# A change to a kernel

A Trainium2 kernel in raw Bass. Each change is traced through the code before it is run; then its result is given, and at the end why.

## The inputs

From the reference program:

~~~python
D_MODEL = 1024
BATCH = 1
SEQ = 256
DEPTH = 2
N_MIXERS = 2
D_FF = 4 * D_MODEL
NORM_EPS = 1e-6
GLA_HEADS = 4
GLA_DK = D_MODEL // 2 // GLA_HEADS
GLA_DV = D_MODEL // GLA_HEADS
GLA_GATE_RANK = 16
GLA_TAU = 16.0
GLA_CHUNK = 64
GLA_IN = 2 * GLA_HEADS * GLA_DK + 2 * D_MODEL + GLA_GATE_RANK
DIFF_HEADS = 8
DIFF_DH = D_MODEL // DIFF_HEADS // 2
DIFF_DV = 2 * DIFF_DH
DIFF_IN = 3 * D_MODEL
ROPE_THETA = 500000.0
ROPE_DIM = DIFF_DH // 4
Q_BLOCK = 128
N_GLA = (DEPTH + 1) // 2
N_DIFF = DEPTH // 2
EPS = 1e-6
BLOCK = 128
RET_HEADS = D_MODEL // 256
RET_DK = 256
RET_DV = 2 * RET_DK
RET_QK = RET_HEADS * RET_DK
RET_V = RET_HEADS * RET_DV
RET_IN = 2 * RET_QK + 2 * RET_V
ROPE_BASE = 10000.0
SB_HEADS = D_MODEL // 64
SB_DH = 64
SB_IN = 3 * SB_HEADS * SB_DH
D_FF_2 = 2816
CONV_W = 3
_drawn_inputs = setup_inputs
def setup_inputs(seed=0):
    out = dict(first_inputs(seed))
    for name, value in second_inputs(seed + 1).items():
        if name != "x":
            out[name + "_2"] = value
    return out
def setup_inputs(seed=0):
    import zlib
    import numpy as np
    out = dict(_drawn_inputs(seed))
    spreads = {}
    factors = {'gla_b_a': 3.28,
     'gla_b_r': 8.0,
     'gla_norm_g': 3.488,
     'diff_subln_g': 3.161,
     'sb_norm_2': 5.107,
     'ffn_norm_2': 3.095,
     'ffn_conv_b_2': 3.135,
     'final_norm_2': 2.82}
    for name, (base, spread) in spreads.items():
        noise = np.random.default_rng([zlib.crc32(name.encode()), seed]).standard_normal(out[name].shape)
        drawn = base * np.exp(spread * noise) if base else spread * noise
        out[name] = __import__('jax').numpy.asarray(drawn.astype(out[name].dtype))
    for name, factor in factors.items():
        out[name] = (out[name] * factor).astype(out[name].dtype)
    return out
~~~

## The kernel

This version passes the check below. Parts that the changes do not touch are left out, as marked.

~~~python
import math
import numpy as np
import concourse.bass as bass
from concourse import mybir
from contextlib import ExitStack
P = 128
T = 256
TT = T // P
D = 1024
KT = D // P
DEPTH = 2
F_MLP = 4 * D
EPS = 1e-6
GH_, GDK, GDV, GCH = 4, 128, 256, 64
GRANK, GTAU = 16, 16.0
# ... lines 16 to 20 left out
FT = F_FFN // P
# ... lines 22 to 24 left out
LAMBDA_INIT = 0.8 - 0.6 * math.exp(-0.3)
NEG = -2.0 ** 100
ROUND = 1.5 * 2.0 ** 23
TURN = (6.28125, 0.0019350051879882812, 3.0199159819e-07)
PI32 = 3.1415925
UNITS = F_MLP // 256
MLP_UNROLL, MLP_BODIES = 4, 3
GROUPS = FT // 2
C_GV, C_GQ, C_GK, C_GR, C_GO = 0, 4, 6, 8, 12
C_M0 = 16
C_DQ = C_M0 + 2 * UNITS
C_DK, C_DV, C_DO = C_DQ + 4, C_DQ + 8, C_DQ + 12
C_M1 = C_DQ + 16
C_RQ = C_M1 + 2 * UNITS
C_RK, C_RV, C_RG, C_RO = C_RQ + 4, C_RQ + 8, C_RQ + 16, C_RQ + 24
C_F0 = C_RQ + 32
C_SQ = C_F0 + 3 * GROUPS
C_SK, C_SV, C_SO = C_SQ + 4, C_SQ + 8, C_SQ + 12
C_F1 = C_SQ + 16
NCHUNK = C_F1 + 3 * GROUPS
SH_T, SC_T, GA_T, SH_C, SC_C, GA_C = range(6)
ADA_PARTS = 6 * DEPTH
ADA_STEPS = ADA_PARTS * KT
ADA_RING = 4
# ... lines 49 to 60 left out
S_CAUS = S_SCAN + T
S_SBM = S_CAUS + 2 * P
S_NU = S_SBM + P
S_NO = S_NU + P
S_INVF = S_NO + P
S_ONE = S_INVF + ROPE_DIM // 2
S_HALF = S_ONE + 1
NSHP = S_HALF + 8
# ... lines 69 to 76 left out
def build(nc, x_d, pos_d, stream_d, ada_d, cols_d, shp_d, retc_d, wa_d, wa2_d, br_d, gng_d, lam_d, sub_d,
# ... lines 78 to 83 left out
    with ctx:
# ... lines 85 to 99 left out
        shp = sb("shp", [P, NSHP])
# ... lines 101 to 106 left out
        lamc = sb("lamc", [P, 4])
        rope = sb("rope", [P, 2, TT, ROPE_DIM // 2])
        posi = sb("posi", [P, TT], i32)
# ... lines 110 to 112 left out
        stat = sb("stat", [P, 2, 16])
# ... lines 114 to 130 left out
        g_wa = at("g_wa", 5120, [KT * GRANK])
        g_wah = at("g_wah", 5248, [KT * GRANK], f32r)
# ... lines 133 to 163 left out
        ang = at("ang", 10752, [4, TT, 8])
# ... lines 165 to 186 left out
        ada_in = [sem(f"ada_in{i}") for i in range(ADA_RING)]
        ada_more = [sem(f"ada_more{i}") for i in range(ADA_RING)]
# ... lines 189 to 195 left out
        shp_in = sem("shp_in")
        x_in = sem("x_in")
        small_in = sem("small_in")
# ... lines 199 to 220 left out
        wah_done = sem("wah_done")
# ... lines 222 to 224 left out
        z_done = sem("z_done")
# ... lines 226 to 279 left out
        ang_done = sem("ang_done")
        rope_done = sem("rope_done")
        lam_sum = sem("lam_sum")
        lam_exp = sem("lam_exp")
# ... lines 284 to 289 left out
        (TR_N0, TR_GO, TR_N1, TR_N2, TR_DO, TR_N3, TR_N4, TR_RA, TR_RB, TR_N5, TR_N6, TR_N7) = range(12)
# ... lines 291 to 311 left out
        def ffn_chunk(c0, g, part):
            if part == 2:
                return c0 + 3 * GROUPS - 1 if g == GROUPS - 1 else ffn_chunk(c0, g + 1, 1) + 1
# ... lines 315 to 320 left out
            k = ap.shape[1]
            return ap.rearrange("p (o k) -> p o k", o=1).to_broadcast([P, n, k])
# ... lines 323 to 330 stand in the diff
                    if part:
# ... lines 332 to 337 stand in the diff
                sp.dma_start(raw[:, c, :], stream_d[c * P:(c + 1) * P, :]).then_inc(raw_in[c], 16)
            with sp.Fori(1, NCHUNK // NSLOT) as i:
                for s in range(NSLOT):
                    sp.wait_ge(lo_done[s], i)
                    sp.dma_start(raw[:, s, :], stream_d[bass.ds((i * NSLOT + s) * P, P), :]).then_inc(raw_in[s], 16)
            for c in range(NCHUNK - NCHUNK % NSLOT, NCHUNK):
                s, v = slot_visit(c)
                sp.wait_ge(lo_done[s], v)
                sp.dma_start(raw[:, s, :], stream_d[c * P:(c + 1) * P, :]).then_inc(raw_in[s], 16)
            for t in range(TT):
                sp.wait_ge(fin_done, 1 + t)
                sp.dma_start(out_d[t * P:(t + 1) * P, :], xn[:, t, :]).then_inc(out_in, 16)
            sp.wait_ge(out_in, 16 * TT)
        @block.gpsimd
        def _(pool):
            pc = Count(pool_chain)
            for dst, src in ((posi[:, :], pos_d), (lamv[:, :], lam_d), (gng[:, :], gng_d), (sub[:, :], sub_d),
                             (g_wa[:, :], wa_d), (g_w2[0:GRANK, :], wa2_d), (row[:, :], br_d)):
                pool.dma_start(dst, src).then_inc(small_in, 16)
# ... lines 357 to 364 left out
            def ada_load(s):
                pool.wait_ge(ada_step, s - ADA_RING + 1)
                pool.dma_start(ada[:, s % ADA_RING, :], ada_d[s * P:(s + 1) * P, :]).then_inc(ada_more[s % ADA_RING], 16)
            pool.wait_ge(shp_in, 16)
# ... lines 369 to 374 left out
            for s in range(2 * KT + ADA_RING, 5 * KT):
                ada_load(s)
            for h in range(GH_):
                pool.wait_ge(gsq_done, 2 * h + 2)
                inverse_rms(stat[:, 1, 2 * h:2 * h + 2], stat[:, 0, 2 * h:2 * h + 2], 2, GDV).then_inc(grs_done, 1)
            norm(1)
            with pool.Fori(0, MLP_BODIES) as i:
                for k in range(KT):
                    pool.wait_ge(ada_step, i * KT + (5 * KT + k - ADA_RING + 1))
                    pool.dma_start(ada[:, k % ADA_RING, :], ada_d[bass.ds((i * KT + (5 * KT + k)) * P, P), :])\
                        .then_inc(ada_more[k % ADA_RING], 16)
            norm(2)
            for s in range(8 * KT, 11 * KT + ADA_RING):
                ada_load(s)
            for h in range(DH_):
                pool.wait_ge(do_act, h + 1)
                inverse_rms(stat[:, 1, 2 * h:2 * h + 2], stat[:, 0, 2 * h:2 * h + 2], 2, DDV).then_inc(drs, 1)
            for s in range(11 * KT + ADA_RING, ADA_STEPS):
                ada_load(s)
            norm(3)
            pool.wait_ge(ada_step, ADA_STEPS)
            pool.dma_start(retc[:, :], retc_d).then_inc(retc_in, 16)
            pool.wait_ge(ada_mm, ADA_PARTS)
# ... lines 398 to 401 left out
            for h in range(RH_):
                pool.wait_ge(rsq, 2 * h + 2)
                inverse_rms(stat[:, 1, 2 * h:2 * h + 2], stat[:, 0, 2 * h:2 * h + 2], 2, RDV).then_inc(rrs, 1)
# ... lines 405 to 407 left out
        def _(act):
            ac = Count(act_chain)
            def hi(c):
                if not isinstance(c, tuple) and c >= NCHUNK:
                    return
                s, v = slot_visit(c)
                act.wait_ge(raw_in[s], v * 16 + 16)
                if isinstance(c, tuple) or v:
                    act.wait_ge(used[s], v)
                act.activation(w_hi[:, s, :], raw[:, s, :], ACT.Copy).then_inc(hi_done[s], 1)
# ... lines 418 to 439 left out
            def split_stage(stage, dst):
                for b in range(4):
                    act.wait_ge(tr_done, 4 * stage + b + 1)
                    act.activation(dst[:, 2 * b:2 * b + 2, :].rearrange("p k t -> p (k t)"), ps[:, 4 + b, :],
                                   ACT.Copy).then_inc(hh_done, 1)
            def read_y(y, dst, scale=1.0, func=ACT.Copy):
# ... lines 446 to 449 left out
            def gate_row(g):
                act.wait_ge(gate_mm, g + 1)
                for j in range(2):
                    last = act.activation(row[:, j * 512:(j + 1) * 512], ps[:, 6 + j, :], ACT.Copy, scale=-1.0)
                last.then_inc(gate_done, 1)
            act.wait_ge(cols_in, 16)
# ... lines 456 to 470 stand in the diff
            hi(0)
            act.wait_ge(gsc_done, 1)
            norm_rows(TR_N0, lambda kt: gsc[:, kt:kt + 1], lambda kt: mod[:, SH_T * KT + kt:SH_T * KT + kt + 1])
            for c in range(1, NSLOT):
                hi(c)
            act.wait_ge(abs_done, 1)
            ac.inc(act.activation(g_t[:, :, :], g_t[:, :, :], ACT.Exp, scale=-1.0))
            act.wait_ge(act_chain, ac.n)
            act.activation(g_t[:, :, :], g_t[:, :, :], ACT.Ln, bias=shp[:, S_ONE:S_ONE + 1]).then_inc(ln_done, 1)
            hi(C_GV + 4)
            hi(C_GV + 5)
# ... lines 482 to 486 left out
            act.activation(g_es[:, :, :], g_t[:, :, :], ACT.Exp, scale=1.0 / GTAU).then_inc(eb_done, 1)
# ... lines 488 to 491 left out
            for b in range(2):
                act.wait_ge(kt_mm, b + 1)
                act.activation(g_kst[:, 2 * b:2 * b + 2, :, :].rearrange("p h t k -> p (h t k)"), ps[:, 6 + b, :],
                               ACT.Copy).then_inc(kst_done, 1)
# ... lines 496 to 501 left out
            for h in range(GH_):
                act.wait_ge(go_mm, h + 1)
                for t in range(TT):
                    k = 2 * h + t
                    act.activation(h_hi[:, k, :], ps[:, h, t * GDV:(t + 1) * GDV], ACT.Square,
                                   accum_out=stat[:, 0, k:k + 1]).then_inc(gsq_done, 1)
# ... lines 508 to 546 left out
            def d_features(dst, n):
                for b in range(4):
                    act.wait_ge(dtr, n + b + 1)
                    act.activation(dst[:, 2 * b:2 * b + 2, :].rearrange("p k t -> p (k t)"), ps[:, 4 + b, :],
                                   ACT.Copy).then_inc(dtr_act, 1)
            for c in range(C_DQ, C_DQ + 3):
                hi(c + 4)
            read_y(Y_DQ, d_q, DDH ** -0.5)
            for c in range(C_DQ + 3, C_DK + 3):
                hi(c + 4)
            read_y(Y_DK, d_k)
            hi(C_DK + 7)
            d_features(d_qt, 0)
            hi(C_DV + 4)
# ... lines 561 to 568 stand in the diff
                for i in range(2):
                    for t, first, n in ((1, 0, 2 * P), (0, 2 * P, P)):
                        k = 2 * i + t
                        last = act.activation(d_p[:, r, i, first:first + n], ps[:, d_bank(h) + i, first:first + n],
                                              ACT.Exp, bias=d_st[:, r, 0, k:k + 1], accum_out=d_st[:, r, 1, k:k + 1])
                last.then_inc(ds_exp, 1)
            def d_out(h):
                act.wait_ge(do_mm, h + 1)
                out = ps[:, 0, (h % 2) * T:(h % 2 + 1) * T].rearrange("p (t k) -> p t k", t=TT)
                for t in range(TT):
                    act.activation(h_lo[:, 2 * (h % 2) + t, 0:DDV], out[:, t, :], ACT.Square,
                                   accum_out=stat[:, 0, 2 * h + t:2 * h + t + 1])
# ... lines 581 to 586 stand in the diff
                    act.wait_ge(da_done, h + 1)
                    d_exp(h + 3)
            split_stage(TR_DO, h_hi)
            for c in range(C_DO, C_DO + 3):
                hi(c + 4)
            gate_row(2)
            act.wait_ge(gsc_done, 4)
            norm(3, X_DIFF, TR_N3, C_DO + 7, lambda kt: gsc[:, 3 * KT + kt:3 * KT + kt + 1],
# ... lines 595 to 597 left out
            norm(5, X_FG, TR_N4, C_RQ + 3, lambda kt: cols[:, COL_RET + kt:COL_RET + kt + 1], None)
# ... lines 599 to 611 left out
            for k in range(TT * RH_):
                act.wait_ge(ro_mm, k + 1)
                junk = (h_hi if k < 4 else h_lo)[:, 2 * (k % 4):2 * (k % 4) + 2, :].rearrange("p k t -> p (k t)")
                act.activation(junk, ps[:, k % 4, :], ACT.Square, accum_out=stat[:, 0, k:k + 1]).then_inc(rsq, 1)
# ... lines 616 to 620 left out
            def ffn(layer, c0):
                def last_tap(g, value):
                    G = GROUPS * layer + g
                    act.wait_ge(*multiplied(ffn_chunk(c0, g, value)))
                    if g >= 2:
                        act.wait_ge(hid_done, 2 * UNITS + G - 1)
# ... lines 627 to 633 left out
                for g in range(GROUPS):
                    last_tap(g, 0)
                    hi(c)
                    act.wait_ge(cg_dve, GROUPS * layer + g + 1)
# ... lines 638 to 641 left out
                    if g:
                        hi(c)
                        c += 1
            ffn(0, C_F0)
            norm(7, X_F0, TR_N6, C_SQ + 3, lambda kt: cols[:, COL_SB + kt:COL_SB + kt + 1], None)
            for n in range(2 * KT // 2):
                act.wait_ge(*multiplied(C_SQ + n))
                dst, m = (s_q, n) if n < 4 else (s_k, n - 4)
                act.activation(dst[:, 2 * m:2 * m + 2, :].rearrange("p k t -> p (k t)"), ps[:, 4 + n % 4, :], ACT.Copy,
                               scale=SDH ** -0.5 if n < 4 else 1.0).then_inc(c_act, 1)
                hi(C_SQ + n + 4)
# ... lines 653 to 659 stand in the diff
                ln = s_b[:, p % 3, 0, :, :]
                if p >= 3:
# ... lines 662 to 664 left out
                ac.inc(act.activation(ln, ln, ACT.Exp, scale=-1.0))
                act.wait_ge(act_chain, ac.n)
                act.activation(ln, ln, ACT.Ln, bias=shp[:, S_ONE:S_ONE + 1]).then_inc(sln, 1)
            def s_exp(p):
                act.wait_ge(e_mm, p + 1)
                act.activation(s_b[:, p % 3, 0, :, :], ps[:, s_bank(p):s_bank(p) + 2, 0:3 * P], ACT.Exp)\
                    .then_inc(sexp, 1)
            def s_out(p):
                act.wait_ge(so_mm, p + 1)
# ... lines 674 to 679 stand in the diff
                    s_out(p - 1)
# ... lines 681 to 683 left out
            for c in range(C_SO, C_SO + 3):
                hi(c + 4)
            norm(8, X_SB, TR_N7, C_SO + 7, lambda kt: cols[:, COL_FFN + KT + kt:COL_FFN + KT + kt + 1], None)
# ... lines 687 to 689 left out
        def _(dve):
            dc = Count(dve_chain)
            def link(instruction):
                dc.inc(instruction)
                dve.wait_ge(dve_chain, dc.n)
            def lo(c):
                if not isinstance(c, tuple) and c >= NCHUNK:
                    return
                s, v = slot_visit(c)
                dve.wait_ge(hi_done[s], v + 1)
                dve.tensor_tensor(w_lo[:, s, :], raw[:, s, :], w_hi[:, s, :].bitcast(f32), ALU.subtract)\
                    .then_inc(lo_done[s], 1)
# ... lines 702 to 711 left out
            def steps(first, n):
                for s in range(first, first + n):
                    if s % KT == 0:
                        dve.wait_ge(ada_mm, s // KT)
                    add_step(s, s % KT, s % ADA_RING, ada_more, 16 * ((s - 2 * KT) // ADA_RING + 1))
            def finish_part(p, bank):
                dve.wait_ge(ada_mm, p + 1)
                dve.tensor_tensor(mod[:, p * KT:(p + 1) * KT], ps[:, bank, 0:KT],
                                  cols[:, COL_ADAB + p * KT:COL_ADAB + (p + 1) * KT], ALU.add).then_inc(mod_done, 1)
# ... lines 721 to 744 left out
            def split_stage(stage, dst, src_hi):
                for b in range(4):
                    dve.wait_ge(hh_done, 4 * stage + b + 1)
                    dve.tensor_tensor(dst[:, 2 * b:2 * b + 2, :].rearrange("p k t -> p (k t)"), ps[:, 4 + b, :],
                                      src_hi[:, 2 * b:2 * b + 2, :].rearrange("p k t -> p (k t)").bitcast(f32),
                                      ALU.subtract).then_inc(hl_done, 1)
            def make_diag(p):
                dve.wait_ge(mod_done, p + 1)
                for kt in range(KT):
                    last = dve.tensor_scalar(diag[:, kt, :], ident, mod[:, p * KT + kt:p * KT + kt + 1], None, ALU.mult)
                last.then_inc(diag_done, 1)
            def add_gated(y, g):
                dve.wait_ge(gate_done, g + 1)
                for b in range(4):
# ... lines 759 to 762 left out
                    dve.tensor_tensor(x[:, b // 2, half], x[:, b // 2, half], xn[:, b // 2, half], ALU.add)\
# ... lines 764 to 812 stand in the diff
            for h in range(GH_):
                last = dve.tensor_scalar(g_z[:, h, :], ps[:, 6 + h // 2, (h % 2) * T:(h % 2 + 1) * T],
                                         cols[:, COL_BA + h:COL_BA + h + 1], None, ALU.add)
            last.then_inc(z_done, 1)
            dve.wait_ge(z_done, 1)
# ... lines 818 to 821 left out
            link(dve.tensor_scalar(g_z[:, :, :], g_z[:, :, :], 0.0, None, ALU.min))
# ... lines 823 to 836 left out
            steps(2 * KT + 4, 4)
            dve.wait_ge(eb_done, 1)
            dve.wait_ge(qzero, 1)
            for n in range(2):
                dve.wait_ge(*multiplied(C_GQ + n))
                for f in range(2):
# ... lines 843 to 845 left out
                    for c in range(2):
                        last = dve.scalar_tensor_tensor(g_q[:, h, :, c, c * GCH:(c + 1) * GCH], src[:, :, c, :],
# ... lines 848 to 856 stand in the diff
                dve.tensor_tensor(flat(g_ki), ps[:, 4 + n, :], flat(g_en), ALU.mult)
                dve.tensor_tensor(flat(g_ks), ps[:, 4 + n, :], flat(g_es), ALU.mult).then_inc(c_dve, 1)
# ... lines 859 to 867 stand in the diff
                                  ps[:, 4 + b, :].rearrange("p (a k) -> p a k", a=4),
                                  bcast(shp[:, S_GLAM:S_GLAM + P], 4), ALU.mult).then_inc(sm_done, 1)
            def state(h):
# ... lines 871 to 875 left out
                link(dve.tensor_copy(st[:, 0, :], kv[0]))
                link(dve.scalar_tensor_tensor(st[:, 1, :], st[:, 0, :], el[:, 4 * h + 1:4 * h + 2], kv[1],
# ... lines 878 to 889 stand in the diff
                dve.tensor_tensor(g_r[:, b // 2, half], ps[:, b, :], row[:, half], ALU.add).then_inc(y_dve, 1)
# ... lines 891 to 894 left out
            link(last)
            for h in range(GH_):
# ... lines 897 to 899 left out
                for t in range(TT):
                    last = dve.scalar_tensor_tensor(g_o[:, t, h * GDV:(h + 1) * GDV], ps[:, h, t * GDV:(t + 1) * GDV],
                                                    stat[:, 1, 2 * h + t:2 * h + t + 1],
# ... lines 903 to 917 stand in the diff
                def unit(u, par):
# ... lines 919 to 922 left out
                    dve.tensor_tensor(hid_lo[:, par, :, :].rearrange("p f t -> p (f t)"), m_sq[:, par, :],
                                      hid_hi[:, par, :, :].rearrange("p f t -> p (f t)").bitcast(f32), ALU.subtract)\
# ... lines 925 to 932 left out
                with dve.Fori(0, MLP_BODIES) as it:
                    for j in range(MLP_UNROLL):
                        unit(it * MLP_UNROLL + (B + 2 + j), j % 2)
                        for q in range(2):
                            c = c0 + 7 + 2 * j + q
                            lo((c % NSLOT, it * 2 + c // NSLOT))
                            if with_ada and j < 2:
                                for k in (4 * j + 2 * q, 4 * j + 2 * q + 1):
                                    if k == 0:
                                        dve.wait_ge(ada_mm, it + 5)
                                    add_step(it * KT + (5 * KT + k), k, k % ADA_RING, ada_more,
                                             it * 32 + 16 * ((3 * KT + k) // ADA_RING + 1))
                    if with_ada:
                        dve.wait_ge(ada_mm, it + 6)
                        dve.tensor_tensor(mod[:, bass.ds(it * KT + 5 * KT, KT)], ps[:, 6, 0:KT],
                                          cols[:, bass.ds(it * KT + (COL_ADAB + 5 * KT), KT)], ALU.add)\
                            .then_inc(mod_done, 1)
                c = c0 + 7 + 2 * MLP_UNROLL * MLP_BODIES
                make_diag(6 * layer + GA_C)
# ... lines 952 to 964 stand in the diff
                x1, x2 = v[:, :, :, 0:8], v[:, :, :, 8:16]
# ... lines 966 to 976 left out
                link(each(ALU.mult, r[3], a1, sin))
                each(ALU.subtract, a1, r[0], r[1])
                each(ALU.add, a2, r[2], r[3]).then_inc(done, 1)
                dve.wait_ge(done, 1)
            for e in range(3):
                lo(C_DQ + e + 4)
                steps(8 * KT + 2 * e, 2)
            lo(C_DQ + 7)
            steps(8 * KT + 6, 2)
            dve.wait_ge(rope_done, 1)
            dve.wait_ge(*(y_read(Y_DQ, 3)))
# ... lines 988 to 1003 stand in the diff
                m = d_st[:, r, 0, :].rearrange("p (i t) -> p i t", i=2)
                dve.tensor_reduce(m[:, :, 1], ps[:, b:b + 2, 0:2 * P], AX, ALU.max, negate=True)
                dve.tensor_reduce(m[:, :, 0], ps[:, b:b + 2, 2 * P:3 * P], AX, ALU.max, negate=True).then_inc(ds_max, 1)
            def d_combine(h):
                r, par = h % 3, h % 2
                dve.wait_ge(ds_exp, h + 1)
                link(dve.reciprocal(d_st[:, r, 2, :], d_st[:, r, 1, :]))
                link(dve.tensor_scalar(d_st[:, r, 2, 2:4], d_st[:, r, 2, 2:4], lamc[:, 0:1], None, ALU.mult))
# ... lines 1012 to 1039 left out
            for h in range(DH_):
                d_transposed(h)
                if h + 1 < DH_:
                    d_combine(h + 1)
                if h + 3 < DH_:
# ... lines 1045 to 1064 stand in the diff
            dve.wait_ge(rstd_done, 5)
            dve.wait_ge(fg_in, 16)
            for t in range(TT):
                dve.scalar_tensor_tensor(x[:, t, :], x[:, t, :], rstd[:, t:t + 1], acc[:, :], ALU.mult, ALU.mult)\
# ... lines 1069 to 1074 stand in the diff
                dst, h = (r_q, n) if n < RH_ else (r_k, n - RH_)
                dve.wait_ge(*multiplied(C_RQ + n))
# ... lines 1077 to 1080 left out
                dve.tensor_tensor(dst[:, 2 * h, :], r_t[:, 0, 0, :], r_t[:, 1, 1, :], ALU.subtract)
                dve.tensor_tensor(dst[:, 2 * h + 1, :], r_t[:, 1, 0, :], r_t[:, 0, 1, :], ALU.add)\
                    .then_inc(rqk_done, 1)
                dve.wait_ge(rqk_done, n + 1)
                lo(C_RQ + n + 4)
# ... lines 1086 to 1093 left out
            for h in range(RH_):
                dve.wait_ge(rrs, h + 1)
                for t in range(TT):
                    k = 2 * h + t
                    g = r_g[:, t, h * RDV:(h + 1) * RDV]
                    dve.scalar_tensor_tensor(g, ps[:, k % 4, :], stat[:, 1, k:k + 1], g, ALU.mult, ALU.mult)\
# ... lines 1100 to 1106 stand in the diff
                    dve.wait_ge(*y_written(y, b))
                    half = slice((b % 2) * 512, (b % 2 + 1) * 512)
                    dve.tensor_tensor(x[:, b // 2, half], x[:, b // 2, half], ps[:, b, :], ALU.add).then_inc(x_done, 1)
# ... lines 1110 to 1115 stand in the diff
                    G = GROUPS * layer + g
                    dve.wait_ge(cv_act if value else cg_act, G + 1)
                    for back in (1, 2):
                        for f in range(2):
# ... lines 1120 to 1122 left out
                            last = dve.scalar_tensor_tensor(v, src, cols[:, k:k + 1], v, ALU.mult, ALU.add)
                        if back == 1:
                            link(last)
                    last.then_inc(cv_dve if value else cg_dve, 1)
                c = c0 + 4
                for g in range(GROUPS):
                    G = GROUPS * layer + g
# ... lines 1130 to 1135 left out
                    link(dve.tensor_tensor(f_p[:, par, :, :], f_cv[:, par, 0, :, :], f_cv[:, par, 1, :, :], ALU.mult))
                    link(dve.tensor_copy(hid_hi[:, par, :, :], f_p[:, par, :, :]))
                    dve.tensor_tensor(hid_lo[:, par, :, :], f_p[:, par, :, :], hid_hi[:, par, :, :].bitcast(f32),
# ... lines 1139 to 1153 stand in the diff
                if p >= 3:
                    dve.wait_ge(e_mm, p - 2)
                dve.scalar_tensor_tensor(s_b[:, p % 3, 1, :, :], ps[:, s_bank(p):s_bank(p) + 2, 0:3 * P], 0.0,
                                         s_b[:, p % 3, 0, :, :], ALU.max, ALU.add).then_inc(spm, 1)
            def s_lo(p):
                dve.wait_ge(so_hi, p + 1)
                dve.tensor_tensor(h_lo[:, p, :], ps[:, so_bank(p), 0:T], h_hi[:, p, :].bitcast(f32), ALU.subtract)\
                    .then_inc(so_lo, 1)
            s_soft(0)
            for p in range(SH_ // 2):
                if p + 1 < SH_ // 2:
# ... lines 1165 to 1176 stand in the diff
            norm_mean(9)
            dve.wait_ge(rstd_done, 10)
# ... lines 1179 to 1183 left out
        def _(pe):
# ... lines 1185 to 1213 left out
            def h_rows(c, i, n, bank_free=None, hb=h_hi, lb=h_lo, fresh=None):
                kt = 2 * (i % 4)
                if fresh is not None:
                    pe.wait_ge(hl_done, 4 * fresh + i % 4 + 1)
                rows(c, lambda k, t: hb[:, kt + k, t * P:(t + 1) * P], lambda k, t: lb[:, kt + k, t * P:(t + 1) * P],
                     i == 0, i == n - 1, bank_free)
            def cols_chunk(c, bank, fresh=None):
                s = chunk_ready(c)
                for f in range(2):
                    out = ps[:, bank, f * T:(f + 1) * T]
                    for kt in range(KT):
                        if fresh is not None and f == 0 and kt % 2 == 0:
                            pe.wait_ge(hl_done, 4 * fresh + kt // 2 + 1)
# ... lines 1227 to 1252 left out
            def sum_part(p, bank):
                pe.wait_ge(ada_step, max(p + 1, 2) * KT)
                if p:
                    pe.wait_ge(mod_done, p)
                for j in range(KT):
                    last = pe.matmul(ps[:, bank, j:j + 1], acc[:, j * P:(j + 1) * P], shp[:, S_ONE:S_ONE + 1],
                                     start=True, stop=True)
                last.then_inc(ada_mm, 1)
            def gate(g):
                pe.wait_ge(diag_done, g + 1)
                for j in range(2):
# ... lines 1264 to 1270 stand in the diff
                pe.wait_ge(ada_in[slot], 16 * ((2 * k + 1) // ADA_RING + 1))
                for j in range(2):
# ... lines 1273 to 1279 stand in the diff
                pe.wait_ge(srow_done, j // 4 + 1)
                last = pe.matmul(ps[:, 1, j:j + 1], srow[0:1, j * P:(j + 1) * P], shp[0:1, S_ONE:S_ONE + 1],
# ... lines 1282 to 1285 left out
            for kt in range(KT):
# ... lines 1287 to 1289 left out
                pe.matmul(out, wa(g_wah, kt), h_hi[:, kt, :], start=kt == 0, stop=False)
                pe.matmul(out, wa(g_wah, kt), h_lo[:, kt, :], start=False, stop=False)
                last = pe.matmul(out, wa(g_wal, kt), h_hi[:, kt, :], start=False, stop=kt == KT - 1)
            last.then_inc(a_mm, 1)
            h_rows(C_GV, 0, 4, lambda b: (mod_done, 2))
# ... lines 1295 to 1298 left out
            last.then_inc(z_mm, 1)
            for i in range(1, 4):
# ... lines 1301 to 1315 stand in the diff
                for h in (2 * b, 2 * b + 1):
                    for t in range(TT):
# ... lines 1318 to 1354 left out
            h_rows(C_GR + 3, 3, 4)
            for h in range(GH_):
                g_output(h)
                if h + 2 < GH_:
# ... lines 1359 to 1366 stand in the diff
            h_rows(C_GO + 3, 3, 4)
            norm(1)
            def mlp(layer, c0, with_ada, stage):
                B = UNITS * layer
                def up(u, par, c, later, fresh=None):
                    if later:
                        pe.wait_ge(relu_done, u - 1)
                    cols_chunk(c, 4 + par, fresh)
# ... lines 1375 to 1415 left out
                    last.then_inc(dtr, 1)
            for i in range(4):
# ... lines 1418 to 1424 stand in the diff
            d_transposes(d_q, 0)
            h_rows(C_DV, 0, 4, lambda b: y_read(Y_DK, b))
            pe.wait_ge(dtr_act, 1)
            sum_part(9, 4)
            h_rows(C_DV + 1, 1, 4)
# ... lines 1430 to 1432 left out
            h_rows(C_DV + 2, 2, 4)
            h_rows(C_DV + 3, 3, 4)
# ... lines 1435 to 1521 left out
            def ffn(layer, c0, stage):
# ... lines 1523 to 1527 left out
                def down(g):
                    pe.wait_ge(hid_done, 2 * UNITS + B + g + 1)
# ... lines 1530 to 1594 left out
def shape_constants():
    shp = np.zeros((P, NSHP), np.float32)
# ... lines 1597 to 1600 left out
    shp[:, S_CAUS:S_CAUS + 2 * P] = np.tile(np.where(c <= r, 0.0, NEG), 2)
# ... lines 1602 to 1661 left out
def kernel(**inputs):
# ... lines 1663 to 1673 left out
    shp, retc = shape_constants()
# ... lines 1675 to 1699 left out
~~~

## The check

Each version is built for the chip and then run in the instruction-level simulator with its race detector on. The run must end, and the outputs must be finite and agree with the reference within bounds. A version can fail by a data race, a semaphore race, a deadlock, NaN or inf, wrong values, a read of memory that it has not written, or a refusal by the build. The simulator fills memory that was never written with NaN and refuses most reads of bytes that still belong to an earlier tile.

## Change 1, to the kernel above

~~~diff
--- before.py
+++ after.py
@@ -323,8 +323,6 @@
         @block.sync
         def _(sp):
             sp.dma_start(cols[:, :], cols_d).then_inc(cols_in, 16)
-            sp.dma_start(x[:, :, :], x_d).then_inc(x_in, 16)
-            sp.dma_start(shp[:, :], shp_d).then_inc(shp_in, 16)
             for s in range(2 * KT):
                 part, k = s % 2, s // 2
                 if s >= ADA_RING:
@@ -332,6 +330,10 @@
                         sp.wait_ge(ada_pe, k - 1)
                     else:
                         sp.wait_ge(ada_step, s - ADA_RING + 2)
+                if s == 2:
+                    sp.dma_start(x[:, :, :], x_d).then_inc(x_in, 16)
+                if s == 3:
+                    sp.dma_start(shp[:, :], shp_d).then_inc(shp_in, 16)
                 first = (part * KT + k) * P
                 sp.dma_start(ada[:, s % ADA_RING, :], ada_d[first:first + P, :]).then_inc(ada_in[s % ADA_RING], 16)
             for c in range(NSLOT):
@@ -456,15 +458,16 @@
             act.activation(csil[:, :], cols[:, COL_C:COL_C + KT], ACT.Silu).then_inc(csil_done, 1)
             act.wait_ge(x_in, 16)
             squares(0, None, xn)
-            act.wait_ge(ang_done, 1)
+            act.wait_ge(small_in, 16 * 7)
+            act.activation(g_wah[:, :], g_wa[:, :], ACT.Copy).then_inc(wah_done, 1)
+            act.wait_ge(ang_done, 2)
             act.activation(rope[:, :, :, :].rearrange("p a t k -> p (a t k)"),
                            ang[:, 2:4, :, :].rearrange("p a t k -> p (a t k)"), ACT.Sin).then_inc(rope_done, 1)
             act.preload_act_table_set("natural_log_exp_and_others")
+            act.wait_ge(lam_sum, 1)
+            act.activation(lamc[:, 2:4], lamc[:, 0:2], ACT.Exp).then_inc(lam_exp, 1)
             act.activation(maskr[:, 0:P], ident, ACT.Copy)
             act.activation(maskr[:, P:4 * P], shp[:, S_CAUS:S_CAUS + 3 * P], ACT.Copy).then_inc(mask_done, 1)
-            act.wait_ge(lam_sum, 1)
-            act.activation(lamc[:, 2:4], lamc[:, 0:2], ACT.Exp).then_inc(lam_exp, 1)
-            act.activation(g_wah[:, :], g_wa[:, :], ACT.Copy).then_inc(wah_done, 1)
             act.wait_ge(ada_pe, KT)
             for j in range(2):
                 act.activation(srow[0:1, j * 512:(j + 1) * 512], ps[0:1, 2 + j, :], ACT.Copy).then_inc(srow_done, 1)
@@ -561,8 +564,8 @@
             hi(C_DV + 5)
             d_features(d_kt, 4)
             hi(C_DV + 6)
+            act.preload_act_table_set("natural_log_exp_and_others")
             read_y(Y_DV, d_v)
-            hi(C_DV + 7)
             def d_exp(h):
                 act.wait_ge(ds_max, h + 1)
                 r = h % 3
@@ -581,6 +584,7 @@
                 act.activation(d_o[:, :, h * DDV:(h + 1) * DDV], out, ACT.Copy).then_inc(do_act, 1)
             for h in range(3):
                 d_exp(h)
+            hi(C_DV + 7)
             for h in range(DH_):
                 d_out(h)
                 if h + 3 < DH_:
@@ -653,7 +657,6 @@
             for c in range(C_SV, C_SV + 3):
                 hi(c + 4)
             read_y(Y_SV, s_v)
-            hi(C_SV + 7)
             act.preload_act_table_set("natural_log_exp_and_others")
             def s_log(p):
                 act.wait_ge(z_ready, p + 1)
@@ -674,6 +677,7 @@
                 act.activation(h_hi[:, p, :], ps[:, so_bank(p), 0:T], ACT.Copy).then_inc(so_hi, 1)
             s_log(0)
             s_log(1)
+            hi(C_SV + 7)
             for p in range(SH_ // 2):
                 s_exp(p)
                 if p >= 1:
@@ -764,49 +768,54 @@
                         .then_inc(x_done, 1)
             def early_step(k):
                 add_step(2 * k, k, 2 * k % ADA_RING, ada_in, 16 * (2 * k // ADA_RING + 1), 2)
+            def angles():
+                dve.wait_ge(small_in, 16 * 7)
+                link(dve.tensor_copy(stat[:, 0, 0:TT], posi[:, :]))
+                for t in range(TT):
+                    last = dve.tensor_scalar(ang[:, 0, t, :], shp[:, S_INVF:S_INVF + 8], stat[:, 0, t:t + 1], None,
+                                             ALU.mult)
+                link(last)
+            def reduce_angle(n, quarter):
+                turns, whole, rest = ang[:, 1, :, :], ang[:, 0, :, :], ang[:, n, :, :]
+                link(dve.tensor_scalar(turns, whole, 1.0 / (2 * math.pi), quarter, ALU.mult, ALU.add))
+                link(dve.tensor_scalar(turns, turns, ROUND, -ROUND, ALU.add, ALU.add))
+                link(dve.scalar_tensor_tensor(rest, turns, -TURN[0], whole, ALU.mult, ALU.add))
+                link(dve.scalar_tensor_tensor(rest, turns, -TURN[1], rest, ALU.mult, ALU.add))
+                link(dve.scalar_tensor_tensor(rest, turns, -TURN[2], rest, ALU.mult, ALU.add))
+                if quarter:
+                    link(dve.tensor_scalar(rest, rest, math.pi / 2, None, ALU.add))
+                dve.tensor_scalar(rest, rest, PI32, -PI32, ALU.min, ALU.max).then_inc(ang_done, 1)
             dve.wait_ge(csil_done, 1)
             early_step(0)
+            early_step(1)
+            dve.wait_ge(shp_in, 16)
             norm_mean(0)
-            early_step(1)
+            early_step(2)
             norm_diag(0, False)
-            early_step(2)
             early_step(3)
+            angles()
             early_step(4)
-            dve.wait_ge(small_in, 16 * 7)
-            dve.wait_ge(shp_in, 16)
-            pf = stat[:, 0, 0:TT]
-            link(dve.tensor_copy(pf, posi[:, :]))
-            for t in range(TT):
-                last = dve.tensor_scalar(ang[:, 0, t, :], shp[:, S_INVF:S_INVF + 8], stat[:, 0, t:t + 1], None, ALU.mult)
-            link(last)
-            for n, quarter in ((2, 0.25), (3, 0.0)):
-                link(dve.tensor_scalar(ang[:, 1, :, :], ang[:, 0, :, :], 1.0 / (2 * math.pi), quarter, ALU.mult, ALU.add))
-                link(dve.tensor_scalar(ang[:, 1, :, :], ang[:, 1, :, :], ROUND, -ROUND, ALU.add, ALU.add))
-                link(dve.scalar_tensor_tensor(ang[:, n, :, :], ang[:, 1, :, :], -TURN[0], ang[:, 0, :, :], ALU.mult, ALU.add))
-                link(dve.scalar_tensor_tensor(ang[:, n, :, :], ang[:, 1, :, :], -TURN[1], ang[:, n, :, :], ALU.mult, ALU.add))
-                link(dve.scalar_tensor_tensor(ang[:, n, :, :], ang[:, 1, :, :], -TURN[2], ang[:, n, :, :], ALU.mult, ALU.add))
-                if quarter:
-                    link(dve.tensor_scalar(ang[:, n, :, :], ang[:, n, :, :], math.pi / 2, None, ALU.add))
-            dve.tensor_scalar(ang[:, 2:4, :, :].rearrange("p a t k -> p (a t k)"),
-                              ang[:, 2:4, :, :].rearrange("p a t k -> p (a t k)"), PI32, -PI32, ALU.min, ALU.max)\
-                .then_inc(ang_done, 1)
+            reduce_angle(2, 0.25)
+            early_step(5)
+            reduce_angle(3, 0.0)
+            early_step(6)
             lv = lamv[:, :].rearrange("p (a b k) -> p a b k", a=2, b=2)
             link(dve.tensor_tensor(lamp[:, :, :], lv[:, :, 0, :], lv[:, :, 1, :], ALU.mult))
             dve.tensor_reduce(lamc[:, 0:2], lamp[:, :, :], AX, ALU.add).then_inc(lam_sum, 1)
             dve.tensor_scalar(sub[:, :], sub[:, :], 1.0 - LAMBDA_INIT, None, ALU.mult)
-            dve.wait_ge(lam_exp, 1)
-            link(dve.tensor_tensor(lamc[:, 0:1], lamc[:, 3:4], lamc[:, 2:3], ALU.subtract))
-            link(dve.tensor_scalar(lamc[:, 0:1], lamc[:, 0:1], -LAMBDA_INIT, None, ALU.add))
+            early_step(7)
             dve.wait_ge(wah_done, 1)
             dve.tensor_tensor(g_wal[:, :], g_wa[:, :], g_wah[:, :].bitcast(f32), ALU.subtract).then_inc(wal_done, 1)
-            for k in range(5, KT):
-                early_step(k)
             finish_part(0, 0)
             finish_part(1, 1)
             norm_scale(0, SC_T)
             norm_split(TR_N0)
             for c in range(NSLOT):
                 lo(c)
+            dve.wait_ge(lam_exp, 1)
+            link(dve.tensor_tensor(lamc[:, 0:1], lamc[:, 3:4], lamc[:, 2:3], ALU.subtract))
+            dve.tensor_scalar(lamc[:, 0:1], lamc[:, 0:1], -LAMBDA_INIT, None, ALU.add)
+            dve.wait_ge(rope_done, 1)
             dve.wait_ge(a_mm, 1)
             dve.tensor_copy(g_a[0:GRANK, :], ps[0:GRANK, 4, 0:T]).then_inc(a_done, 1)
             dve.wait_ge(z_mm, 1)
@@ -848,9 +857,9 @@
                                                         GDK ** -0.5, dec[:, :, c, :], ALU.mult, ALU.mult)
                 last.then_inc(c_dve, 1)
                 lo(C_GQ + n + 4)
-                steps(3 * KT + 2 * n, 2)
-                if n == 0:
+                if n:
                     finish_part(2, 6)
+                    steps(3 * KT, 4)
             for n in range(2):
                 dve.wait_ge(*multiplied(C_GK + n))
                 flat = lambda a: a[:, 2 * n:2 * n + 2, :].rearrange("p h t -> p (h t)")
@@ -859,9 +868,9 @@
                 lo(C_GK + n + 4)
                 steps(3 * KT + 4 + 2 * n, 2)
             lo(C_GR + 4)
+            lo(C_GR + 5)
             finish_part(3, 6)
             steps(4 * KT, 2)
-            lo(C_GR + 5)
             for b in range(2):
                 dve.wait_ge(sc_mm, b + 1)
                 dve.tensor_tensor(g_sm[:, 2 * b:2 * b + 2, :, :].rearrange("p h t k -> p (h t) k"),
@@ -878,12 +887,10 @@
                                               ALU.mult, ALU.add))
                 dve.scalar_tensor_tensor(st[:, 2, :], st[:, 1, :], el[:, 4 * h + 2:4 * h + 3], kv[2],
                                          ALU.mult, ALU.add).then_inc(st_done, 1)
-            steps(4 * KT + 2, 3)
             lo(C_GR + 6)
+            steps(4 * KT + 2, 2)
             state(0)
             state(1)
-            steps(4 * KT + 5, 3)
-            lo(C_GR + 7)
             for b in range(4):
                 dve.wait_ge(*y_written(Y_GR, b))
                 half = slice((b % 2) * 512, (b % 2 + 1) * 512)
@@ -903,15 +910,17 @@
                                                     g_r[:, t, h * GDV:(h + 1) * GDV], ALU.mult, ALU.mult)
                 last.then_inc(o_done, 1)
             split_stage(TR_GO, h_lo, h_hi)
+            lo(C_GR + 7)
+            steps(4 * KT + 4, 4)
+            make_diag(GA_T)
             lo(C_GO + 4)
-            make_diag(GA_T)
             finish_part(4, 4)
             norm_scale(1, SC_C)
-            for c in range(C_GO + 1, C_GO + 3):
-                lo(c + 4)
+            lo(C_GO + 5)
             add_gated(Y_GOUT, 0)
             norm_diag(1)
             norm_split(TR_N1)
+            lo(C_GO + 6)
             lo(C_GO + 7)
             def mlp(layer, c0, with_ada):
                 B = UNITS * layer
@@ -952,13 +961,15 @@
                 for i in range(2 + MLP_UNROLL * MLP_BODIES, UNITS):
                     unit(B + i, i % 2)
                     lo(c)
-                    lo(c + 1)
+                    if i < UNITS - 1:
+                        lo(c + 1)
                     c += 2
             mlp(0, C_M0, True)
             norm_scale(2, 6 + SC_T)
             add_gated(Y_M0, 1)
             norm_diag(2)
             norm_split(TR_N2)
+            lo(C_DQ + 2)
             lo(C_DQ + 3)
             def rotate(q, done):
                 v = q[:, :, :].rearrange("p t (g k) -> p t g k", k=DDH)
@@ -988,16 +999,20 @@
             rotate(d_q, rope_q)
             for e in range(4):
                 lo(C_DK + e + 4)
-                if e == 0:
+                if e == 1:
                     finish_part(8, 4)
-                steps(9 * KT + 2 * e, 2)
+                    steps(9 * KT, 4)
+                if e > 1:
+                    steps(9 * KT + 2 * e, 2)
             dve.wait_ge(*(y_read(Y_DK, 3)))
             rotate(d_k, rope_k)
             for e in range(4):
-                lo(C_DV + e + 4)
+                if e < 3:
+                    lo(C_DV + e + 4)
                 if e == 0:
                     finish_part(9, 4)
-                steps(10 * KT + 2 * e, 2)
+                if e < 2:
+                    steps(10 * KT + 3 * e, 3)
             def d_maxima(h):
                 dve.wait_ge(ds_mm, h + 1)
                 b, r = d_bank(h), h % 3
@@ -1045,20 +1060,24 @@
                     d_maxima(h + 3)
                 if h >= 1:
                     d_scale(h - 1)
+                if h == 2:
+                    lo(C_DV + 7)
+                if h == 4:
+                    steps(10 * KT + 6, 2)
             make_diag(6 + GA_T)
             d_scale(DH_ - 1)
             split_stage(TR_DO, h_lo, h_hi)
             lo(C_DO + 4)
             finish_part(10, 4)
             norm_scale(3, 6 + SC_C)
-            steps(11 * KT, 3)
-            for e in range(1, 3):
-                lo(C_DO + e + 4)
-                steps(11 * KT + 3 * e, 3 if e == 1 else 2)
+            steps(11 * KT, 4)
+            lo(C_DO + 5)
             add_gated(Y_DOUT, 2)
             norm_diag(3)
             norm_split(TR_N3)
+            lo(C_DO + 6)
             lo(C_DO + 7)
+            steps(11 * KT + 4, 4)
             mlp(1, C_M1, False)
             add_gated(Y_M1, 3)
             norm_mean(4)
@@ -1069,6 +1088,7 @@
                     .then_inc(x_done, 1)
             norm_diag(5)
             norm_split(TR_N4)
+            lo(C_RQ + 2)
             lo(C_RQ + 3)
             dve.wait_ge(retc_in, 16)
             for n in range(2 * RH_):
@@ -1100,7 +1120,7 @@
                         .then_inc(ry, 1)
             split_stage(TR_RA, h_lo, h_hi)
             split_stage(TR_RB, y_lo, y_hi)
-            for c in range(C_RO, C_RO + 7):
+            for c in range(C_RO, C_RO + 6):
                 lo(c + 4)
             def add_plain(y):
                 for b in range(4):
@@ -1110,6 +1130,7 @@
             add_plain(Y_ROUT)
             norm_diag(6)
             norm_split(TR_N5)
+            lo(C_RO + 10)
             lo(C_RO + 11)
             def ffn(layer, c0):
                 def earlier_taps(g, value):
@@ -1139,15 +1160,16 @@
                                       ALU.subtract).then_inc(hid_done, 1)
                     lo(c + 1)
                     c += 2
-                    if g:
+                    if 0 < g < GROUPS - 1:
                         lo(c)
                         c += 1
             ffn(0, C_F0)
             add_plain(Y_F0)
             norm_diag(7)
             norm_split(TR_N6)
+            lo(C_SQ + 2)
             lo(C_SQ + 3)
-            for c in range(C_SQ, C_SQ + 12):
+            for c in range(C_SQ, C_SQ + 11):
                 lo(c + 4)
             def s_soft(p):
                 dve.wait_ge(sln, p + 1)
@@ -1165,12 +1187,15 @@
                     s_soft(p + 1)
                 if p >= 1:
                     s_lo(p - 1)
+                if p == 1:
+                    lo(C_SV + 7)
             s_lo(SH_ // 2 - 1)
-            for c in range(C_SO, C_SO + 3):
+            for c in range(C_SO, C_SO + 2):
                 lo(c + 4)
             add_plain(Y_SOUT)
             norm_diag(8)
             norm_split(TR_N7)
+            lo(C_SO + 6)
             lo(C_SO + 7)
             ffn(1, C_F1)
             add_plain(Y_F1)
@@ -1264,7 +1289,6 @@
                     last = pe.matmul(ps[:, 6 + j, :], shp[:, S_NO:S_NO + P],
                                      diag[:, 4 * j:4 * j + 4, :].rearrange("p k n -> p (k n)"), start=True, stop=True)
                 last.then_inc(gate_mm, 1)
-            pe.wait_ge(shp_in, 16)
             pe.wait_ge(csil_done, 1)
             for k in range(KT):
                 slot = (2 * k + 1) % ADA_RING
@@ -1273,7 +1297,8 @@
                     last = pe.matmul(ps[0:1, 2 + j, :], csil[:, k:k + 1], ada[:, slot, j * 512:(j + 1) * 512],
                                      start=k == 0, stop=k == KT - 1)
                 last.then_inc(ada_pe, 1)
-                if k == 1:
+                if k == 2:
+                    pe.wait_ge(shp_in, 16)
                     norm(0)
             sum_part(0, 0)
             for j in range(KT):
@@ -1301,15 +1326,14 @@
                 h_rows(C_GV + i, i, 4)
             for n in range(2):
                 cols_chunk(C_GQ + n, 4 + n)
-                if n == 0:
-                    pe.wait_ge(z_done, 1)
-                    sum_part(2, 6)
+            pe.wait_ge(z_done, 1)
+            sum_part(2, 6)
             for n in range(2):
                 pe.wait_ge(c_dve, n + 1)
                 cols_chunk(C_GK + n, 4 + n)
             h_rows(C_GR, 0, 4, lambda b: y_read(Y_GV, b))
+            h_rows(C_GR + 1, 1, 4)
             sum_part(3, 6)
-            h_rows(C_GR + 1, 1, 4)
             pe.wait_ge(c_dve, 4)
             pe.wait_ge(mod_done, 4)
             for b in range(2):
@@ -1359,8 +1383,8 @@
                     chunk_states(h + 2)
             transposes(TR_GO, g_o, lambda b: (o_done, b + 1))
             h_rows(C_GO, 0, 4, fresh=TR_GO)
+            h_rows(C_GO + 1, 1, 4, fresh=TR_GO)
             sum_part(4, 4)
-            h_rows(C_GO + 1, 1, 4, fresh=TR_GO)
             h_rows(C_GO + 2, 2, 4, fresh=TR_GO)
             pe.wait_ge(hl_done, 4 * (TR_GO + 1))
             gate(0)
@@ -1418,7 +1442,7 @@
                 h_rows(C_DQ + i, i, 4, fresh=TR_N2)
             for i in range(4):
                 h_rows(C_DK + i, i, 4, lambda b: y_read(Y_DQ, b))
-                if i == 0:
+                if i == 1:
                     sum_part(8, 4)
             pe.wait_ge(rope_q, 1)
             pe.wait_ge(mod_done, 9)
~~~

### Trace

1. Hunks in order.
   - SP: the `x` and `shp` loads move inside the early `ada` loop, at s = 2 and s = 3.
   - ACT start: `g_wah` copy moves earlier behind `small_in`, `ang_done` is now awaited at 2, and the `lam_exp` activation moves before the mask copies.
   - ACT later: `hi(C_DV + 7)` goes behind three `d_exp`, `hi(C_SV + 7)` behind two `s_log`, and one table preload is added.
   - DVE start: `angles`/`reduce_angle` split up, interleaved with `early_step`; the `lamc` tail moves and a `rope_done` wait is added.
   - DVE GLA: `steps`, `finish_part(2..4)`, `lo(C_GR + 5..7)` and `lo(C_GO + ..)` reordered.
   - `mlp`, `ffn` and other sections: the last `lo` moves behind `norm_split`.
   - DVE attention: steps of parts 9, 10 and 11 redistributed; two of part 10 land at `h == 4` of the head loop.
   - PE: the `shp_in` wait and `norm(0)` go to k == 2; `sum_part(2)`, `(3)`, `(4)` and `(8)` each move one chunk later.

2. SP and early steps. Can the ring stall? s = 0..3 have no ring wait, so x and shp issue before ada loads 2 and 3. s = 4 waits `ada_step` >= 2, met by `early_step(0)`, which adds 2. s = 5 waits `ada_pe` >= 1 (PE k = 0), s = 6 waits `ada_step` >= 4, s = 9 waits `ada_pe` >= 3 (PE k = 2, before `norm(0)`). s = 11 needs PE k = 3, after `norm(0)`, which needs `norm_diag(0)`; DVE issues that after `early_step(2)`, which uses s = 4 only. No cycle.

3. Angles. Who reads `ang` too early? ACT waits `ang_done` >= 2, one increment per `reduce_angle` call. The shared `turns` is rewritten after its last reader was `link`ed. `ident` and `shp` reads on DVE follow the new `dve.wait_ge(shp_in, 16)`. `lamc[:, 0:1]` is overwritten only after `lam_exp` >= 1, so ACT's read of `lamc[:, 0:2]` is finished. Its last write has no link, but later linked instructions on the same FIFO come long before `d_combine` reads it. `rope_done` is awaited before `g_a`, replacing the order that `lam_exp` used to give.

4. `g_wah`. ACT waits all 7 × 16 of `small_in` before reading `g_wa`; DVE waits `wah_done` before subtracting. Closed.

5. Part 2 and part 3. `sum_part(2, 6)` needs `ada_step` >= 24, met by `steps(2 * KT + 4, 4)`. It follows `z_done`, so bank 6 has been read out. `steps(3 * KT, 4)` starts with `wait_ge(ada_mm, 3)`, so `acc` is not overwritten early. `sum_part(3, 6)` waits `mod_done` >= 3. `lo(C_GR + 5)` now precedes `finish_part(3, 6)`; its `hi` needs `used` of `C_GR + 1`, which PE now multiplies before `sum_part(3)`. The exact ACT place of that `hi` is left out, so nothing is claimed from it.

6. Part 4 against the Pool queue. Does Pool stay blocked when its reciprocal roots are needed? `ada_load(s)` waits `ada_step >= s - ADA_RING + 1`; the range ends at s = 39, needing 36. `steps(4 * KT, 2)` and `steps(4 * KT + 2, 2)` finish steps 32..35, giving `ada_step` = 36. Pool therefore passes to `gsq_done` and `grs_done` before DVE reaches `g_o`, although steps 36..39 now come after `split_stage(TR_GO, ...)`. This closes exactly. `sum_part(4, 4)` needs 40, reached by `steps(4 * KT + 4, 4)` before `finish_part(4, 4)`; bank 4 was released by `hl_done`, which `h_rows(C_GO + 1, 1, ...)` awaits.

7. `mlp` tail. i = 14 does c0+31 and c0+32, i = 15 does c0+33 only; c0+34 is `C_DQ + 2` or `C_RQ + 2`, and both are added after the norm. Down products use chunks below c0+32, so PE does not need the delayed one first.

8. Parts 9 and 10. For part 9, e = 1 runs 72..75, e = 2 runs 76, 77 and e = 3 runs 78, 79: eight in all. For part 10, e = 0 runs 80..82, e = 1 runs 83..85, and `e < 2` stops there. Before the head loop `ada_step` is therefore 86, where the old code had 88. The last two come from `if h == 4: steps(10 * KT + 6, 2)`.

9. The same Pool question as step 6, at this place. The unchanged Pool code is `for s in range(8 * KT, 11 * KT + ADA_RING): ada_load(s)`, s = 64..91, and only then `for h in range(DH_): pool.wait_ge(do_act, h + 1); inverse_rms(...).then_inc(drs, 1)`. s = 89 waits 86: met. s = 90 waits 87: not met until step 86 runs. s = 91 waits 88: needs step 87. Pool's program is one stream, so `inverse_rms` for head 0 cannot issue while that wait is pending.

10. What does DVE do before h == 4? h = 0: `d_transposed(0)`, `d_combine(1)`, `d_maxima(3)`. h = 1: the same kind of work, then `d_scale(0)`. That function's body is left out. Its lag of one head behind the product, and the fact that `drs` announces `stat[:, 1, 2h:2h+2]` for the scaling of head h, fix its need: the inverse RMS of head 0. It must wait `drs` >= 1 for that value to exist. In iteration h the `steps` line stands after `d_scale(h - 1)`, so `d_scale(0)` to `d_scale(3)` all precede step 86.

11. Closing the loop: DVE in `d_scale(0)` waits `drs` >= 1; `drs` comes from Pool; Pool sits at s = 90 on `ada_step` >= 87; `ada_step` 87 comes only from DVE's `steps(86, 2)` at h = 4. No other engine increments `ada_step` here: the early two-at-a-time increments are long finished and the `mlp` steps are part 5..7. The cycle does not depend on timing. The old code reached 88 in the `C_DV` loop, before any head, so Pool was free.

12. Remaining places, briefly. `steps(11 * KT, 4)` plus `steps(11 * KT + 4, 4)` count eight. The `ffn` guard `0 < g < GROUPS - 1` drops one `lo`, restored by `lo(C_SQ + 2)` for the first layer; for the second that index is at or beyond `NCHUNK`, where `lo` returns. `lo(C_SV + 7)` at p == 1 matches ACT's `hi` after two `s_log`.

13. Weighing: the start-up reordering and part 4 are covered by their counts, part 4 with exactly 36 against 36. Part 10 falls short, 86 against 87, with Pool and DVE waiting on each other in the differential attention heads on every schedule. One unseen line is the `drs` wait inside `d_scale`, which the data flow requires. The run is expected to stop there before any output is stored.

Verdict before the run: it deadlocks (chance of passing: 4 in 100).

### Result

The version deadlocked.

~~~text
DeadlockException: Deadlock detected!
simulate(): machine quiescent with 12 timeline(s) still parked — deadlock:
  Core 0: DVE waits for PL, PL waits for DVE.
  The program has branches, so an instruction said to be still to come may never run.
  Core 0: DVE is stuck at I-2836 (TensorScalarPtr, kernel.py:1048): drs (Sem199) is 0 and must be >= 1. PL I-439 (TensorTensor, kernel.py:362) would add 1, but comes 3 instructions after I-433, where PL is stuck; 7 more instructions would add to it.
  Core 0: PL is stuck at I-433 (DMACopy, kernel.py:369): ada_step (Sem125) is 86 and must be >= 87. DVE I-2904 (TensorScalarPtr, kernel.py:714) would add 1, but comes 44 instructions after I-2836, where DVE is stuck; 9 more instructions would add to it.
  Core 0: PE is stuck at I-5996 (EventSemaphore, just before kernel.py:1490): dat_done (Sem196) is 2 and must be >= 3. DVE I-2840 (TensorCopy, kernel.py:1043) would add 1, but comes 3 instructions after I-2836, where DVE is stuck; 5 more instructions would add to 
~~~

## Trying a fix

Step 11 found it: DVE I-2836 wants `drs` >= 1, while Pool I-433 is s = 90, holding at `ada_step` 86 of 87. Pool must load only through s = 89 before the heads and resume at s = 90 afterwards, leaving the two DVE steps at `h == 4`.

~~~diff
--- before.py
+++ after.py
@@ -387,10 +387,10 @@
                         .then_inc(ada_more[k % ADA_RING], 16)
             norm(2)
-            for s in range(8 * KT, 11 * KT + ADA_RING):
+            for s in range(8 * KT, 11 * KT + 2):
                 ada_load(s)
             for h in range(DH_):
                 pool.wait_ge(do_act, h + 1)
                 inverse_rms(stat[:, 1, 2 * h:2 * h + 2], stat[:, 0, 2 * h:2 * h + 2], 2, DDV).then_inc(drs, 1)
-            for s in range(11 * KT + ADA_RING, ADA_STEPS):
+            for s in range(11 * KT + 2, ADA_STEPS):
                 ada_load(s)
             norm(3)
~~~

Load 89 needs exactly 86, so Pool reaches the head roots. Steps 86 and 87 use loads already issued; 90 and 91 follow the heads, when `ada_step` is 88, in time for `steps(11 * KT, 4)`. Load 95 needs 92, which those steps supply. The risk is the unprinted places of `sum_part(10, ...)` and `sum_part(11, ...)`: each must not hold PE before its later steps. Bank 4 and the printed `finish_part(10, 4)` make a place after the heads likely. Chance of passing: 85 in 100.

The patched version passed the check.

The run confirms that ending the first loop at s = 89 removes the deadlock; the patched version was not run on a chip. It cures the fault. It gives up issuing loads 90 and 91 before the heads' roots. The split between s = 89 and s = 90 is not forced: by the counts, ending at 87 and resuming at 88 also feeds both steps. The places of `sum_part(10, ...)` and `sum_part(11, ...)` were guessed at; the pass shows no deadlock there.

## Why change 1 failed

A wait holds back all that follows it in its engine's stream, so a load queued before the roots may need no step that comes after them. `ada_load` asks for s - 3. Before the change, `ada_step` reached 88 ahead of the heads, just what load 91 needs. A chip would hang as well (not run): the Trainium skill on debugging hangs lists unsatisfiable semaphore waits as a cause.

The trace in hindsight. The verdict of the trace was right, and by the real cause; steps 8 to 11 decided it, and they hold. Step 10 rested on left-out lines: the `drs` wait in `d_scale` was inferred from the data flow, and the message confirms it. Step 11's claim that only DVE raises `ada_step` there agrees with the message, which names a DVE instruction and counts 9 more, as many as the steps 87 to 95 that DVE has left; it does not name the engine of those 9. The recount of step 6, 36 against 36, also holds. The end of step 3 does not hold: DVE still waits for `lam_exp` in the line group just before `dve.wait_ge(rope_done, 1)`, and ACT still runs that activation after the `rope` one, so the `rope_done` wait replaces no order that `lam_exp` has ceased to give; the verdict does not rest on it. The start-up and GLA parts were passed without a stop, and the patched version keeps those lines.

To carry over. When a change moves the steps that free a load ring into or past a loop that also consumes other work of the loading engine, compare, for each wait of the loop on that work, the count reached before the wait with the highest count that the loading engine waits for ahead of that work in its stream.
